# A change to a kernel

A Trainium2 kernel in raw Bass. Each change is traced through the code before it is run; then its result is given, and at the end why.

## The inputs

From the reference program:

~~~python
D_MODEL = 1024
BATCH = 1
SEQ = 512
DEPTH = 2
MEM_LEN = 256
RMS_EPS = 1e-6
POOL_GROUPS = 4
POOL_GROUP_W = D_MODEL // 16
POOL_W = POOL_GROUPS * POOL_GROUP_W
POOL_WINDOWS = (2, 4, 8, 16)
MOBA_HEADS = 4
MOBA_HD = D_MODEL // 16
MOBA_W = MOBA_HEADS * MOBA_HD
MOBA_BLOCK = 256
MOBA_TOPK = 3
MOBA_Q_CHUNK = 16
ROPE_THETA = 500000.0
ROPE_DIMS = MOBA_HD // 4
DN_HEADS = 8
DN_HD = D_MODEL // 16
DN_W = DN_HEADS * DN_HD
DN_CONV = 4
DN_CHUNK = 64
N_BRANCH = 3
OFF_POOL = 0
OFF_MOBA = OFF_POOL + POOL_W
OFF_DN_QKV = OFF_MOBA + 3 * MOBA_W
OFF_DN_BETA = OFF_DN_QKV + 3 * DN_W
OFF_DN_ALPHA = OFF_DN_BETA + DN_HEADS
OFF_DN_Z = OFF_DN_ALPHA + DN_HEADS
OFF_GATE = OFF_DN_Z + DN_W
IN_COLS = OFF_GATE + N_BRANCH * D_MODEL
XA_HEADS = 4
XA_HD = D_MODEL // 8
XA_W = XA_HEADS * XA_HD
DENSE_FF = 2816
N_EXPERTS = 8
MOE_TOPK = 2
EXPERT_FF = DENSE_FF // 2
N_DENSE = (DEPTH + 1) // 2
N_MOE = DEPTH // 2
kernel_name = "hybrid_pool_moba_gdn_moe_block"
~~~

The reference program's inputs, by name, type and shape:

~~~text
x: float32 [1, 512, 1024]
mem: float32 [1, 256, 1024]
positions: int32 [1, 512]
mix_norm_g: float32 [2, 1024]
w_in: float32 [2, 1024, 6160]
pool_w: float32 [2, 4, 64, 64]
pool_scale: float32 [2, 256]
dn_conv_w: float32 [2, 4, 1536]
dn_a_log: float32 [2, 8]
dn_dt_bias: float32 [2, 8]
dn_norm_g: float32 [2, 64]
w_up_pool: float32 [2, 256, 1024]
w_up_moba: float32 [2, 256, 1024]
w_up_dn: float32 [2, 512, 1024]
w_out: float32 [2, 1024, 1024]
xa_norm_g: float32 [2, 1024]
mem_norm_g: float32 [2, 1024]
xa_wq: float32 [2, 1024, 512]
xa_wkv: float32 [2, 1024, 1024]
xa_wo: float32 [2, 512, 1024]
ffn_norm_g: float32 [2, 1024]
dense_w_gate_up: float32 [1, 1024, 5632]
dense_w_down: float32 [1, 2816, 1024]
moe_router: float32 [1, 1024, 8]
moe_w_gate_up: float32 [1, 8, 1024, 2816]
moe_w_down: float32 [1, 8, 1408, 1024]
final_norm_g: float32 [1024]
~~~

## The kernel

This version passes the check below. Parts that the changes do not touch are left out, as marked.

~~~python
from contextlib import ExitStack
import numpy as np
import concourse.bass as bass
from concourse import mybir
F32 = mybir.dt.float32
F32R = mybir.dt.float32r
I32 = mybir.dt.int32
ALU = mybir.AluOpType
ACT = mybir.ActivationFunctionType
AX = mybir.AxisListType
P = 128
SEQ = 512
D = 1024
DEPTH = 2
MEM = 256
KT = D // P
TT = SEQ // P
RMS_EPS = 1e-6
POOL_WINDOWS = (2, 4, 8, 16)
HD = 64
PAIRS = 4
CH = 64
NC = SEQ // CH
MOBA_PAIRS = 2
XH = 4
FF = 1408
FT = FF // P
NE = 8
DENSE_PARTS = 2
UNIT = KT * P
BIG = FT * P
MIX_UNITS = 2 + 2 + MOBA_PAIRS * 2 + PAIRS * 4 + KT * 4 + KT + 4 + XH * 2 + KT // 2
LEVELS = 6
ROPE_HALF = 8
ROPE_THETA = 500000.0
NEG = -1e30
MAGIC = 12582912.0
V_MIXG, V_XAG, V_MEMG, V_FFNG, V_FING = 0, 8, 16, 24, 32
V_CONV = 40
V_POOLS = 88
V_DNG = 90
V_ALOG = 91
V_DTB = 95
V_DENSE = 99
NV = 100
C_ID, C_ONE, C_BONE, C_ROT, C_UB, C_VB = 0, 128, 256, 384, 512, 640
C_V64, C_U64, C_LOW, C_UPI, C_ID64, C_LV1 = 768, 832, 896, 960, 1024, 1088
C_LVT = 1152
C_CAUS = C_LVT + LEVELS * 64
C_CNT = C_CAUS + SEQ
C_FREQ = C_CNT + 2 * SEQ
C_RANK = C_FREQ + 1
C_EPS = C_RANK + NE
NCST = C_EPS + 1
# ... lines 55 to 92 left out
def program(nc, x_t, mem_t, pos, cst, vec, wsm, wst, wdn, out_t):
    ctx = ExitStack()
    with ctx:
        def sb(name, shape, dt=F32):
            return ctx.enter_context(nc.sbuf_tensor(name, shape, dt))
        def sem(name):
            return ctx.enter_context(nc.semaphore(name))
        X = sb("X", [P, KT, SEQ])
        h_hi = sb("h_hi", [P, KT, SEQ], F32R)
        h_lo = sb("h_lo", [P, KT, SEQ], F32R)
        C = sb("C", [P, NCST])
        vecs = sb("vecs", [P, NV])
        NSM = 2 * P + KT * 16 + KT * NE
        wsmall = sb("wsmall", [P, NSM])
        raw = sb("raw", [P, 2, BIG])
        w_hi = sb("w_hi", [P, 2, BIG], F32R)
        w_lo = sb("w_lo", [P, 2, BIG], F32R)
        ropeC = sb("ropeC", [P, SEQ])
        ropeS = sb("ropeS", [P, SEQ])
# ... lines 112 to 116 left out
        tE = sb("tE", [P, SEQ])
        B_hi = sb("B_hi", [P, FT, SEQ], F32R)
        B_lo = sb("B_lo", [P, FT, SEQ], F32R)
        AR_COLS = 11500
        with ExitStack() as same:
            def first(name, shape, dt):
                return same.enter_context(nc.sbuf_tensor(name, shape, dt))
# ... lines 124 to 128 left out
        AR = sb("AR", [P, AR_COLS])
        at = [0]
        def arena(*shape):
            n = int(np.prod(shape))
            a = AR[:, at[0]:at[0] + n]
            at[0] += n
            assert at[0] <= AR_COLS, at[0]
            if len(shape) == 2:
                return a.rearrange("p (a b) -> p a b", a=shape[0])
            if len(shape) == 3:
                return a.rearrange("p (a b c) -> p a b c", a=shape[0], b=shape[1])
            return a
        ps = ctx.enter_context(nc.psum_tensor("ps", [P, 8, SEQ], F32))
        ident = C[:, C_ID:C_ID + P]
        id64 = C[:, C_ID64:C_ID64 + CH]
        at[0] = 0
        Vt = arena(TT, 256)
        vh = arena(TT, P)
        qT = arena(SEQ)
# ... lines 148 to 163 left out
        at_cv = at[0]
        cv = arena(3, 4 + SEQ)
        end_cv, at[0] = at[0], at_cv
        XX, MT, P1 = (arena(NC, CH) for _ in range(3))
        at[0] = end_cv
        qkv = arena(3, SEQ)
        zz = arena(SEQ)
        E1, E2, A_, AT, XT = (arena(NC, CH) for _ in range(5))
        kd, kg, vb, Uu, wT, aq, oo = (arena(NC, CH) for _ in range(7))
        St = arena(CH)
        vn = arena(CH)
        ost = arena(NC)
        at[0] = 0
        cg = arena(NE, SEQ)
        lg, oh1, oh2, tt1, comb = (arena(TT, NE) for _ in range(5))
        m1, m2, m3 = (arena(TT) for _ in range(3))
        cb = arena(TT, P)
        gu = arena(SEQ)
        at[0] = 2 * KT * MEM
        xv = arena(2, XH * P)
        xvh = arena(2, P)
        xq = arena(SEQ)
        xk = arena(MEM)
        xp = arena(MEM)
        xpT = arena(2, SEQ)
        xst = arena(4)
        memx = arena(KT, MEM)
        at[0] = 0
        final = arena(KT, SEQ)
        gts = [tB, tC, tD]
        load_x = sem("load_x")
        load_mem = sem("load_mem")
        load_pos = sem("load_pos")
        load_cst = sem("load_cst")
        load_vec = sem("load_vec")
        load_sm = sem("load_sm")
        raw_full = [sem(f"raw_full{s}") for s in range(2)]
        raw_free = [sem(f"raw_free{s}") for s in range(2)]
        split_full = [sem(f"split_full{s}") for s in range(2)]
        split_free = [sem(f"split_free{s}") for s in range(2)]
        pool_own = sem("pool_own")
        act_own = sem("act_own")
        dve_own = sem("dve_own")
        acc_free = [sem(f"acc_free{s}") for s in range(2)]
        to_act = sem("to_act")
        to_dve = sem("to_dve")
        act_pe = sem("act_pe")
        dve_pe = sem("dve_pe")
        act_dve = sem("act_dve")
        dve_act = sem("dve_act")
        dve_sp = sem("dve_sp")
        store_out = sem("store_out")
        block = ctx.enter_context(nc.Block())
        @block.sync
        def _(sp):
            sp.dma_start(C[:, :], cst).then_inc(load_cst, 16)
            sp.dma_start(tA[:, :].bitcast(I32), pos.to_broadcast([P, SEQ])).then_inc(load_pos, 16)
            sp.dma_start(X[:, :, :], x_t).then_inc(load_x, 16)
            for s in range(2):
                sp.sem_inc(raw_free[s], 1)
            with sp.Fori(0, DEPTH) as lay:
                sp.wait_ge(dve_sp, 1).then_inc(dve_sp, -1)
                sp.dma_start(vecs[:, :], vec[bass.ds(lay, 1)].rearrange("a p n -> (a p) n")).then_inc(load_vec, 16)
                sp.dma_start(wsmall[:, :], wsm[bass.ds(lay, 1)].rearrange("a p n -> (a p) n")).then_inc(load_sm, 16)
                with sp.Fori(0, MIX_UNITS // 2) as i:
                    for s in range(2):
                        sp.wait_ge(raw_free[s], 1).then_inc(raw_free[s], -1)
                        sp.dma_start(raw[:, s, 0:UNIT],
                                     wst[bass.ds(lay * (MIX_UNITS + DENSE_PARTS * 2 * FT) + i * 2 + s, 1)]
                                     .rearrange("a p n -> (a p) n")).then_inc(raw_full[s], 16)
                with sp.Fori(0, lay * (NE - DENSE_PARTS) + DENSE_PARTS) as e:
                    with sp.Fori(0, FT) as i:
                        for s in range(2):
                            sp.wait_ge(raw_free[s], 1).then_inc(raw_free[s], -1)
                            sp.dma_start(raw[:, s, 0:UNIT],
                                         wst[bass.ds(lay * (MIX_UNITS + DENSE_PARTS * 2 * FT) + MIX_UNITS
                                                     + e * (2 * FT) + i * 2 + s, 1)]
                                         .rearrange("a p n -> (a p) n")).then_inc(raw_full[s], 16)
                    with sp.Fori(0, KT // 2) as i:
                        for s in range(2):
                            sp.wait_ge(raw_free[s], 1).then_inc(raw_free[s], -1)
                            sp.dma_start(raw[:, s, :],
                                         wdn[bass.ds(lay * (DENSE_PARTS * KT) + e * KT + i * 2 + s, 1)]
                                         .rearrange("a p n -> (a p) n")).then_inc(raw_full[s], 16)
            sp.wait_ge(dve_sp, 1).then_inc(dve_sp, -1)
            sp.wait_ge(dve_sp, 1).then_inc(dve_sp, -1)
            sp.dma_start(out_t, final).then_inc(store_out, 16)
            sp.wait_ge(store_out, 16)
        @block.gpsimd
        def _(pool):
            for s in range(2):
                pool.sem_inc(split_free[s], 1)
            def split(s, n):
                pool.wait_ge(raw_full[s], 16).then_inc(raw_full[s], -16)
                pool.wait_ge(split_free[s], 1).then_inc(split_free[s], -1)
                nc.gpsimd.tensor_copy(w_hi[:, s, 0:n], raw[:, s, 0:n]).then_inc(pool_own, 1)
                pool.wait_ge(pool_own, 1).then_inc(pool_own, -1)
                nc.gpsimd.tensor_tensor(w_lo[:, s, 0:n], raw[:, s, 0:n], w_hi[:, s, 0:n].bitcast(F32),
                                        ALU.subtract).then_inc(pool_own, 1)
                pool.wait_ge(pool_own, 1).then_inc(pool_own, -1)
                pool.sem_inc(raw_free[s], 1)
                pool.sem_inc(split_full[s], 1)
            with pool.Fori(0, DEPTH) as lay:
                with pool.Fori(0, MIX_UNITS // 2):
                    for s in range(2):
                        split(s, UNIT)
                with pool.Fori(0, lay * (NE - DENSE_PARTS) + DENSE_PARTS):
                    with pool.Fori(0, FT):
                        for s in range(2):
                            split(s, UNIT)
                    with pool.Fori(0, KT // 2):
                        for s in range(2):
                            split(s, BIG)
        @block.tensor
        def _(pe):
            mm = nc.tensor.matmul
            def prod3(acc, whi, wlo, xhi, xlo, start, stop):
                mm(acc, wlo, xhi, start=start, stop=False)
                mm(acc, whi, xlo, start=False, stop=False)
                return mm(acc, whi, xhi, start=False, stop=stop)
            def unit(s, hi, lo, n=SEQ, nk=KT):
                pe.wait_ge(split_full[s], 1).then_inc(split_full[s], -1)
                pe.wait_ge(acc_free[s], 1).then_inc(acc_free[s], -1)
                for k in range(nk):
                    last = prod3(ps[:, s, 0:n], w_hi[:, s, k * P:(k + 1) * P], w_lo[:, s, k * P:(k + 1) * P],
                                 hi[:, k, 0:n], lo[:, k, 0:n], k == 0, k == nk - 1)
                return last
            def sumsq(n=SEQ):
                for k in range(KT):
                    pe.wait_ge(act_pe, 1).then_inc(act_pe, -1)
                    mm(ps[:, 2, 0:n], C[:, C_ONE:C_ONE + P], (tA, tE)[k % 2][:, 0:n],
                       start=(k == 0), stop=(k == KT - 1)).then_inc(to_act, 1)
            def both(o, a, b, n):
                for h in range(2):
                    q = slice(h * HD, (h + 1) * HD)
                    last = mm(o(q), a(q), b(q), start=True, stop=True)
                return last
            def cs(n):
                return slice(n * CH, (n + 1) * CH)
            pe.wait_ge(load_cst, 16)
            for s in range(2):
                pe.sem_inc(acc_free[s], 1)
            with pe.Fori(0, DEPTH) as lay:
                pe.wait_ge(load_sm, 16).then_inc(load_sm, -16)
                sumsq()
                pe.wait_ge(dve_pe, 1).then_inc(dve_pe, -1)
                for s in range(2):
                    unit(s, h_hi, h_lo).then_inc(to_dve, 1)
                for b in range(2):
                    pe.wait_ge(dve_pe, 1).then_inc(dve_pe, -1)
                    mm(ps[:, 2 + b, :], wsmall[:, b * P:(b + 1) * P], (tB, tC)[b][:, :],
                       start=True, stop=True).then_inc(to_dve, 1)
                for s in range(2):
# ... lines 317 to 319 left out
                    for t in range(TT):
                        for k in range(4):
                            last = prod3(ps[:, 2 + t, 0:256], h_hi[:, 4 * s + k, t * P:(t + 1) * P],
                                         h_lo[:, 4 * s + k, t * P:(t + 1) * P],
                                         w_hi[:, s, k * 256:(k + 1) * 256], w_lo[:, s, k * 256:(k + 1) * 256],
                                         s == 0 and k == 0, s == 1 and k == 3)
                    last.then_inc(to_act, 1)
                pe.wait_ge(act_pe, 1).then_inc(act_pe, -1)
                with pe.Fori(0, MOBA_PAIRS):
                    for s in range(2):
# ... lines 330 to 334 left out
                    for h in range(2):
                        q = slice(h * HD, (h + 1) * HD)
                        for t in range(TT):
# ... lines 338 to 343 left out
                            last.then_inc(to_act, 1)
                            pe.wait_ge(act_pe, 1).then_inc(act_pe, -1)
                            for k in range(nk):
                                last = mm(ps[q, 5, t * P:(t + 1) * P], vh[:, k, q], pT[:, k, :],
# ... lines 348 to 355 left out
                last.then_inc(to_act, 1)
                pe.wait_ge(act_pe, 1).then_inc(act_pe, -1)
                for n in range(NC):
                    for h in range(2):
# ... lines 360 to 365 left out
                mm(ps[:, 2, 128:160], C[:, C_BONE:C_BONE + P], tok[:, 0, :], start=True, stop=True).then_inc(to_act, 1)
                pe.wait_ge(act_pe, 1).then_inc(act_pe, -1)
                with pe.Fori(0, PAIRS):
                    for u in range(4):
                        unit(u % 2, h_hi, h_lo).then_inc(to_dve if u < 3 else to_act, 1)
                    for u in range(2):
                        pe.wait_ge(act_pe, 1).then_inc(act_pe, -1)
                        mm(ps[:, 2 + u, :], C[:, C_BONE:C_BONE + P], (tA, tE)[u][:, :], start=True, stop=True).then_inc(to_act, 1)
                    pe.wait_ge(dve_pe, 1).then_inc(dve_pe, -1)
# ... lines 375 to 378 left out
                    Q, K, V = (qkv[:, i, :] for i in range(3))
# ... lines 380 to 389 left out
                    for l in range(1, LEVELS):
# ... lines 391 to 393 left out
                        last.then_inc(to_act, 1)
                        pe.wait_ge(act_pe, 1).then_inc(act_pe, -1)
                        for n in range(NC):
                            both(lambda q: ps[q, 3, cs(n)], lambda q: XT[q, n, :], lambda q: P1[q, n, :], CH)
# ... lines 398 to 403 left out
                    last.then_inc(to_act, 1)
                    pe.wait_ge(act_pe, 1).then_inc(act_pe, -1)
                    for n in range(NC):
                        both(lambda q: ps[q, 4, 0:CH], lambda q: wT[q, n, :], lambda q: St[q, :], CH).then_inc(to_dve, 1)
# ... lines 408 to 417 left out
                with pe.Fori(0, KT):
# ... lines 419 to 422 left out
                    for br, (k0, k1) in enumerate(((0, 2), (2, 4), (4, 8))):
                        for k in range(k0, k1):
                            last = prod3(ps[:, 2 + br, :], w_hi[:, 1, k * P:(k + 1) * P], w_lo[:, 1, k * P:(k + 1) * P],
                                         B_hi[:, k, :], B_lo[:, k, :], k == k0, k == k1 - 1)
                    last.then_inc(to_dve, 1)
# ... lines 428 to 435 left out
                for u in range(4):
                    s = u % 2
                    pe.wait_ge(split_full[s], 1).then_inc(split_full[s], -1)
                    for t in range(2):
                        for k in range(2):
                            last = prod3(ps[:, 4 + t, :], N_hi[:, 2 * u + k, t * P:(t + 1) * P],
                                         N_lo[:, 2 * u + k, t * P:(t + 1) * P],
                                         w_hi[:, s, k * SEQ:(k + 1) * SEQ], w_lo[:, s, k * SEQ:(k + 1) * SEQ],
                                         u == 0 and k == 0, u == 3 and k == 1)
                    last.then_inc(to_act, 1)
                pe.wait_ge(act_pe, 1).then_inc(act_pe, -1)
                with pe.Fori(0, XH):
                    unit(0, h_hi, h_lo).then_inc(to_dve, 1)
                    unit(1, N_hi, N_lo, MEM).then_inc(to_dve, 1)
                    pe.wait_ge(dve_pe, 1).then_inc(dve_pe, -1)
                    for t in range(TT):
# ... lines 452 to 455 left out
                        last.then_inc(to_act, 1)
                        pe.wait_ge(act_pe, 1).then_inc(act_pe, -1)
                    for k in range(2):
                        last = mm(ps[:, 5, :], xvh[:, k, :], xpT[:, k, :], start=(k == 0), stop=(k == 1))
                    last.then_inc(to_dve, 1)
                    pe.wait_ge(dve_pe, 1).then_inc(dve_pe, -1)
                with pe.Fori(0, KT // 4):
                    for s in range(2):
                        pe.wait_ge(split_full[s], 1).then_inc(split_full[s], -1)
                        pe.wait_ge(acc_free[s], 1).then_inc(acc_free[s], -1)
                        for j in range(2):
                            for k in range(4):
                                c = (j * 4 + k) * P
                                last = prod3(ps[:, (s, 2 + s)[j], :], w_hi[:, s, c:c + P], w_lo[:, s, c:c + P],
                                             B_hi[:, k, :], B_lo[:, k, :], k == 0, k == 3)
                        last.then_inc(to_dve, 1)
# ... lines 472 to 475 left out
                        c = 2 * P + KT * 16 + k * NE
                        for part in (h_lo, h_hi):
                            last = mm(ps[:, 4 + t, 0:NE], part[:, k, t * P:(t + 1) * P].bitcast(F32), wsmall[:, c:c + NE],
                                      start=(k == 0 and part is h_lo), stop=(k == KT - 1 and part is h_hi))
                last.then_inc(to_dve, 1)
                with pe.Fori(0, NE):
                    pe.wait_ge(dve_pe, 1).then_inc(dve_pe, -1)
                    for t in range(TT):
                        last = mm(ps[:, 3, t * P:(t + 1) * P], cb[:, t, :], ident, start=True, stop=True)
                    last.then_inc(to_dve, 1)
                pe.wait_ge(dve_pe, 1).then_inc(dve_pe, -1)
                with pe.Fori(0, lay * (NE - DENSE_PARTS) + DENSE_PARTS):
                    with pe.Fori(0, FT):
                        unit(0, h_hi, h_lo).then_inc(to_act, 1)
                        unit(1, h_hi, h_lo).then_inc(to_dve, 1)
                    pe.wait_ge(dve_pe, 1).then_inc(dve_pe, -1)
                    with pe.Fori(0, KT // 2):
                        for s in range(2):
                            unit(s, B_hi, B_lo, nk=FT).then_inc(to_dve, 1)
            sumsq()
        @block.scalar
        def _(act):
            def fn(out, in_, f, *posts, **kw):
                nc.scalar.activation(out, in_, f, **kw).then_inc(act_own, 1)
                act.wait_ge(act_own, 1).then_inc(act_own, -1)
                for p in posts:
                    act.sem_inc(p, 1)
            def rsqrt(out, in_, scale, *posts):
                fn(out, in_, ACT.Ln, scale=scale, bias=C[0:out.shape[0], C_EPS:C_EPS + 1])
                fn(out, out, ACT.Exp, *posts, scale=-0.5)
            def norm(src, n=SEQ):
                for k in range(KT):
                    if k >= 2:
                        act.wait_ge(to_act, 1).then_inc(to_act, -1)
                    fn((tA, tE)[k % 2][:, 0:n], src[:, k, 0:n], ACT.Square, act_pe)
                for _ in range(2):
                    act.wait_ge(to_act, 1).then_inc(to_act, -1)
                rsqrt(rinv[:, 0:n], ps[:, 2, 0:n], 1.0 / D, act_dve)
            act.wait_ge(load_cst, 16)
            act.wait_ge(load_x, 16)
            for t in (ropeC, ropeS):
                act.wait_ge(dve_act, 1).then_inc(dve_act, -1)
                fn(t[:, :], t[:, :], ACT.Sin, act_dve)
            with act.Fori(0, DEPTH) as lay:
                act.wait_ge(dve_act, 1).then_inc(dve_act, -1)
                norm(X)
                for s in range(2):
                    act.wait_ge(to_act, 1).then_inc(to_act, -1)
                    act.sem_inc(split_free[s], 1)
                fn(Vt, ps[:, 2:6, 0:256], ACT.Copy, act_pe)
                with act.Fori(0, MOBA_PAIRS):
                    for h in range(2):
                        for t in range(TT):
                            nk = t + 1
                            act.wait_ge(dve_act, 1).then_inc(dve_act, -1)
                            fn(pr[:, 0:nk * P], sc[:, 0:nk * P], ACT.Exp, act_dve, bias=stat[:, 0:1], accum_out=stat[:, 1:2])
                            act.wait_ge(to_act, 1).then_inc(to_act, -1)
                            fn(pT[:, 0:nk, :].rearrange("p a b -> p (a b)"), ps[:, 4, 0:nk * P], ACT.Copy, act_pe)
                act.wait_ge(to_act, 1).then_inc(to_act, -1)
                fn(baT[0:16, :], ps[0:16, 2, :], ACT.Copy, act_pe)
                act.wait_ge(dve_act, 1).then_inc(dve_act, -1)
                fn(spl[:, 0], spl[:, 0], ACT.Exp)
                fn(spl[:, 0], spl[:, 0], ACT.Ln, bias=C[:, C_ONE:C_ONE + 1])
                fn(ealog, vecs[:, V_ALOG:V_ALOG + PAIRS], ACT.Exp)
                fn(spl[:, 1], ba[:, 0], ACT.Exp, act_dve, scale=-1.0)
                act.wait_ge(to_act, 1).then_inc(to_act, -1)
                fn(tok[:, 3, :], ps[:, 2, 0:32], ACT.Exp)
                fn(tok[:, 4, :], ps[:, 2, 64:96], ACT.Exp)
                fn(tok[:, 5, :], ps[:, 2, 128:160], ACT.Exp, act_pe, act_dve)
                with act.Fori(0, PAIRS):
                    for u in range(3):
                        act.wait_ge(dve_act, 1).then_inc(dve_act, -1)
                        fn(qkv[:, u, :], (tB, tC, tD)[u][:, :], ACT.Silu)
                        if u < 2:
                            fn((tA, tE)[u][:, :], qkv[:, u, :], ACT.Square, act_pe)
                    act.wait_ge(to_act, 1).then_inc(to_act, -1)
                    act.sem_inc(split_free[1], 1)
                    fn(zz, ps[:, 1, :], ACT.Silu, acc_free[1])
                    for u in range(2):
                        act.wait_ge(to_act, 1).then_inc(to_act, -1)
                        rsqrt((tA, tE)[u][:, :], ps[:, 2 + u, :], 1.0, act_dve)
                    act.wait_ge(to_act, 1).then_inc(to_act, -1)
                    fn(E1.rearrange("p a b -> p (a b)"), ps[:, 4, :], ACT.Exp)
                    fn(E2.rearrange("p a b -> p (a b)"), ps[:, 5, :], ACT.Exp, act_dve)
                    for l in range(1, LEVELS):
                        act.wait_ge(to_act, 1).then_inc(to_act, -1)
                        fn(P1.rearrange("p a b -> p (a b)"), ps[:, 2, :], ACT.Copy, act_pe)
                    act.wait_ge(to_act, 1).then_inc(to_act, -1)
                    fn(Uu.rearrange("p a b -> p (a b)"), ps[:, 2, :], ACT.Copy)
                    fn(wT.rearrange("p a b -> p (a b)"), ps[:, 3, :], ACT.Copy, act_pe)
                    act.wait_ge(dve_act, 1).then_inc(dve_act, -1)
                    rsqrt(ost, ost, 1.0 / HD, act_dve)
                with act.Fori(0, KT):
                    act.wait_ge(dve_act, 1).then_inc(dve_act, -1)
                    for b, s in enumerate((0, 1, 0)):
                        act.wait_ge(to_act, 1).then_inc(to_act, -1)
                        act.sem_inc(split_free[s], 1)
                        fn(gts[b][:, :], ps[:, s, :], ACT.Sigmoid, acc_free[s], act_dve)
                act.wait_ge(dve_act, 1).then_inc(dve_act, -1)
                act.wait_ge(dve_act, 1).then_inc(dve_act, -1)
                act.dma_start(memx, mem_t).then_inc(load_mem, 16)
                norm(X)
                act.wait_ge(load_mem, 16).then_inc(load_mem, -16)
                norm(memx, MEM)
                for u in range(4):
                    act.wait_ge(to_act, 1).then_inc(to_act, -1)
                    act.sem_inc(split_free[u % 2], 1)
                fn(xv, ps[:, 4:6, :], ACT.Copy, act_pe)
                with act.Fori(0, XH):
                    for t in range(TT):
                        act.wait_ge(dve_act, 1).then_inc(dve_act, -1)
                        fn(xp, ps[:, 3, 0:MEM], ACT.Exp, act_dve, bias=xst[:, 0:1], scale=float(P) ** -0.5,
                           accum_out=xst[:, 1:2])
                        act.wait_ge(to_act, 1).then_inc(to_act, -1)
                        fn(xpT[:, :, t * P:(t + 1) * P], ps[:, 4, 0:MEM].rearrange("p (a b) -> p a b", a=2), ACT.Copy, act_pe)
                act.wait_ge(dve_act, 1).then_inc(dve_act, -1)
                norm(X)
                act.wait_ge(dve_act, 1).then_inc(dve_act, -1)
                fn(m3, m3, ACT.Exp, act_dve)
                with act.Fori(0, lay * (NE - DENSE_PARTS) + DENSE_PARTS):
                    with act.Fori(0, FT):
                        act.wait_ge(to_act, 1).then_inc(to_act, -1)
                        act.sem_inc(split_free[0], 1)
                        act.wait_ge(dve_act, 1).then_inc(dve_act, -1)
                        fn(gu, ps[:, 0, :], ACT.Silu, acc_free[0], act_dve)
                act.wait_ge(dve_act, 1).then_inc(dve_act, -1)
            act.wait_ge(dve_act, 1).then_inc(dve_act, -1)
            norm(X)
        @block.vector
        def _(dve):
            V = nc.vector
            def v(ins, *posts):
                ins.then_inc(dve_own, 1)
                dve.wait_ge(dve_own, 1).then_inc(dve_own, -1)
                for p in posts:
                    dve.sem_inc(p, 1)
            def parts(src, hi, lo, *posts):
                v(V.tensor_copy(hi, src))
                v(V.tensor_tensor(lo, src, hi.bitcast(F32), ALU.subtract), *posts)
            def tile_of(t, i):
                return t[:, bass.ds(i, 1), :].rearrange("p a n -> p (a n)")
            def norm(src, g, hi, lo, n=SEQ):
                dve.wait_ge(act_dve, 1).then_inc(act_dve, -1)
                for k in range(KT):
                    tmp = (tB, tC)[k % 2][:, 0:n]
                    v(V.scalar_tensor_tensor(out=tmp, in0=src[:, k, 0:n], scalar=vecs[:, g + k:g + k + 1],
                                             in1=rinv[:, 0:n], op0=ALU.mult, op1=ALU.mult))
                    parts(tmp, hi[:, k, 0:n], lo[:, k, 0:n])
                dve.sem_inc(dve_pe, 1)
            def rows(col, w):
                return C[:, None, col:col + w].to_broadcast([P, NC, w])
            def chan(i):
                return tk[:, i, :, None].to_broadcast([P, NC, CH])
            dve.wait_ge(load_cst, 16)
            dve.wait_ge(load_pos, 16)
            v(V.tensor_copy(tB[:, :], tA[:, :].bitcast(I32)))
            v(V.tensor_scalar(tB[:, :], tB[:, :], C[:, C_FREQ:C_FREQ + 1], None, ALU.mult))
            v(V.tensor_scalar(tC[:, :], tB[:, :], float(1 / (2 * np.pi)), MAGIC, ALU.mult, ALU.add))
            v(V.tensor_scalar(tC[:, :], tC[:, :], MAGIC, None, ALU.subtract))
            c1 = 6.28125
            c2 = float(np.float32(np.round((2 * np.pi - c1) * 2 ** 22) / 2 ** 22))
            c3 = float(2 * np.pi - c1 - c2)
            for c in (c1, c2, c3):
                v(V.scalar_tensor_tensor(out=tB[:, :], in0=tC[:, :], scalar=-c, in1=tB[:, :], op0=ALU.mult, op1=ALU.add))
            v(V.tensor_scalar(tC[:, :], tB[:, :], float(np.pi / 2), None, ALU.add))
            v(V.tensor_scalar(tD[:, :], tC[:, :], float(np.pi), -2 * float(np.pi), ALU.is_gt, ALU.mult))
            v(V.tensor_tensor(tC[:, :], tC[:, :], tD[:, :], ALU.add))
            for t, src in ((ropeC, tC), (ropeS, tB)):
                v(V.tensor_scalar(t[:, :], src[:, :], 3.14159, -3.14159, ALU.min, ALU.max), dve_act)
            for _ in range(2):
                dve.wait_ge(act_dve, 1).then_inc(act_dve, -1)
            dve.sem_inc(dve_act, 1)
            dve.sem_inc(dve_sp, 1)
            with dve.Fori(0, DEPTH) as lay:
                dve.wait_ge(load_vec, 16).then_inc(load_vec, -16)
                norm(X, V_MIXG, h_hi, h_lo)
                for b in range(2):
                    v(V.memset(px[b][:, 0:16], 0.0))
                    v(V.memset(pw[b][:, 0:16], 0.0))
                    dve.wait_ge(to_dve, 1).then_inc(to_dve, -1)
                    dve.sem_inc(split_free[b], 1)
                    v(V.tensor_copy(px[b][:, 16:], ps[:, b, :]), acc_free[b])
                def shifted(o, i, sh, rows=slice(0, P)):
                    v(V.tensor_tensor(o[rows, :], i[rows, 16:], i[rows, 16 - sh:16 + SEQ - sh], ALU.add))
                lo_half, hi_half = slice(0, HD), slice(HD, P)
                for b, out in ((0, tB), (1, tC)):
                    shifted(pw[0][:, 16:], px[b], 1)
                    if b == 1:
                        shifted(pw[1][:, 16:], pw[0], 2)
                        shifted(pw[0][:, 16:], pw[1], 4)
                    v(V.tensor_copy(out[lo_half, :], pw[0][lo_half, 16:]))
                    shifted(out[:, :], pw[0], (2, 8)[b], hi_half)
                    v(V.tensor_tensor(out[:, :], out[:, :], C[:, C_CNT + b * SEQ:C_CNT + (b + 1) * SEQ], ALU.mult))
                    v(V.tensor_tensor(out[:, :], out[:, :], px[b][:, 16:], ALU.subtract), dve_pe)
                for b in range(2):
                    dve.wait_ge(to_dve, 1).then_inc(to_dve, -1)
                    v(V.tensor_scalar(tD[:, :], ps[:, 2 + b, :], vecs[:, V_POOLS + b:V_POOLS + b + 1], None, ALU.mult))
                    parts(tD[:, :], B_hi[:, b, :], B_lo[:, b, :])
                dve.sem_inc(dve_pe, 1)
                with dve.Fori(0, MOBA_PAIRS) as j:
                    for s in range(2):
                        dve.wait_ge(to_dve, 1).then_inc(to_dve, -1)
                        dve.sem_inc(split_free[s], 1)
                        v(V.tensor_copy((qT, kT)[s], ps[:, s, :]), acc_free[s], dve_pe)
                    for s in range(2):
                        dve.wait_ge(to_dve, 1).then_inc(to_dve, -1)
                        x = (qT, kT)[s]
                        v(V.tensor_tensor(tB[:, :], ps[:, 2 + s, :], ropeS[:, :], ALU.mult))
                        v(V.tensor_tensor(x, x, ropeC[:, :], ALU.mult))
                        v(V.tensor_tensor(x, x, tB[:, :], ALU.add))
                    v(V.tensor_copy(vh, Vt[:, :, bass.ds(j * P, P)]), dve_pe)
                    for h in range(2):
                        for t in range(TT):
# ... lines 689 to 715 left out
                with dve.Fori(0, PAIRS) as j:
# ... lines 717 to 722 left out
                    for u in range(3):
                        dve.wait_ge(to_dve, 1).then_inc(to_dve, -1)
                        dve.sem_inc(split_free[u % 2], 1)
                        v(V.tensor_copy(cv[:, u, 4:], ps[:, u % 2, :]), acc_free[u % 2])
                        y = (tB, tC, tD)[u][:, :]
# ... lines 728 to 743 left out
                    def bank(b):
                        return ps[:, b, :].rearrange("p (a b) -> p a b", a=NC)
# ... lines 746 to 782 left out
                with dve.Fori(0, KT) as n:
                    dve.wait_ge(to_dve, 1).then_inc(to_dve, -1)
                    dve.sem_inc(split_free[1], 1)
                    for b in range(3):
                        dve.wait_ge(act_dve, 1).then_inc(act_dve, -1)
# ... lines 788 to 791 left out
                with dve.Fori(0, KT // 2) as i:
                    for s in range(2):
                        dve.wait_ge(to_dve, 1).then_inc(to_dve, -1)
                        dve.sem_inc(split_free[s], 1)
                        x = tile_of(X, i * 2 + s)
                        v(V.tensor_tensor(x, x, ps[:, s, :], ALU.add), acc_free[s])
# ... lines 798 to 800 left out
                with dve.Fori(0, XH) as h:
                    dve.wait_ge(to_dve, 1).then_inc(to_dve, -1)
                    dve.sem_inc(split_free[0], 1)
                    v(V.tensor_copy(xq, ps[:, 0, :]), acc_free[0])
                    dve.wait_ge(to_dve, 1).then_inc(to_dve, -1)
                    dve.sem_inc(split_free[1], 1)
                    v(V.tensor_copy(xk, ps[:, 1, 0:MEM]), acc_free[1])
                    v(V.tensor_copy(xvh, xv[:, :, bass.ds(h * P, P)]), dve_pe)
                    for t in range(TT):
                        dve.wait_ge(to_dve, 1).then_inc(to_dve, -1)
# ... lines 811 to 817 left out
                with dve.Fori(0, KT // 4) as i:
                    for s in range(2):
                        dve.wait_ge(to_dve, 1).then_inc(to_dve, -1)
                        dve.sem_inc(split_free[s], 1)
                        for jj in range(2):
                            x = tile_of(X, i * 4 + 2 * s + jj)
# ... lines 824 to 829 left out
                def spread(m):
                    return m[:, :, None].to_broadcast([P, TT, NE])
                def best(m, oh):
                    v(V.tensor_reduce(m, lg, AX.X, ALU.max))
                    v(V.tensor_tensor(tt1, lg, spread(m), ALU.is_ge))
                    v(V.tensor_tensor(tt1, tt1, rank, ALU.mult))
                    v(V.tensor_reduce(m3, tt1, AX.X, ALU.max))
                    v(V.tensor_tensor(oh, tt1, spread(m3), ALU.is_ge))
# ... lines 838 to 856 left out
                with dve.Fori(0, lay * (NE - DENSE_PARTS) + DENSE_PARTS) as e:
                    with dve.Fori(0, FT) as i:
                        dve.wait_ge(act_dve, 1).then_inc(act_dve, -1)
                        dve.wait_ge(to_dve, 1).then_inc(to_dve, -1)
                        dve.sem_inc(split_free[1], 1)
                        v(V.tensor_tensor(tB[:, :], gu, ps[:, 1, :], ALU.mult), acc_free[1], dve_act)
                        v(V.tensor_tensor(tB[:, :], tB[:, :], tile_of(cg, e), ALU.mult))
                        parts(tB[:, :], tile_of(B_hi, i), tile_of(B_lo, i))
                    dve.sem_inc(dve_pe, 1)
                    with dve.Fori(0, KT // 2) as i:
                        for s in range(2):
                            dve.wait_ge(to_dve, 1).then_inc(to_dve, -1)
                            dve.sem_inc(split_free[s], 1)
                            x = tile_of(X, i * 2 + s)
                            v(V.tensor_tensor(x, x, ps[:, s, :], ALU.add), acc_free[s])
                dve.sem_inc(dve_act, 1)
                dve.sem_inc(dve_sp, 1)
            dve.wait_ge(act_dve, 1).then_inc(act_dve, -1)
            for k in range(KT):
                v(V.scalar_tensor_tensor(out=final[:, k, :], in0=X[:, k, :],
                                         scalar=vecs[:, V_FING + k:V_FING + k + 1],
                                         in1=rinv[:, :], op0=ALU.mult, op1=ALU.mult))
            dve.sem_inc(dve_sp, 1)
def by_partition(w):
    return w.reshape(w.shape[0] // P, P, w.shape[1]).transpose(1, 0, 2)
def tiles(w, n_out):
    a = by_partition(w)
    k, n = a.shape[1], w.shape[1]
    a = a.reshape(P, k, n // (P * n_out), n_out, P).transpose(2, 0, 3, 1, 4)
    return a.reshape(n // (P * n_out), P, n_out * k * P)
def rows_first(w, k):
    a = by_partition(w)
    n = w.shape[1]
    return a.reshape(P, a.shape[1] // k, k, n).transpose(1, 0, 2, 3).reshape(-1, P, k * n)
# ... lines 891 to 909 left out
def ffn_streams(w_gate_up, w_down, e):
    ff = w_gate_up.shape[1] // 2
    c = slice(e * FF, (e + 1) * FF)
    gate, up = tiles(w_gate_up[:, 0:ff][:, c], 1), tiles(w_gate_up[:, ff:][:, c], 1)
    return [x[j:j + 1] for j in range(FT) for x in (gate, up)], tiles(w_down[c], 1)
def kernel(**inputs):
    import concourse.bacc as bacc
# ... lines 917 to 945 left out
    arrays = {
# ... lines 947 to 951 left out
        "wsm": small,
        "wst": np.concatenate(stream, axis=0),
        "wdn": np.concatenate(down, axis=0),
    }
    arrays = {k: np.ascontiguousarray(v) for k, v in arrays.items()}
    args = [nc.dram_tensor(k, v.shape, mybir.dt.from_np(v.dtype), kind="ExternalInput").ap() for k, v in arrays.items()]
    out = nc.dram_tensor("out_t", (P, KT, SEQ), F32, kind="ExternalOutput").ap()
# ... lines 959 to 963 left out
~~~

## The check

Each version is built for the chip and then run in the instruction-level simulator with its race detector on. The run must end, and the outputs must be finite and agree with the reference within bounds. A version can fail by a data race, a semaphore race, a deadlock, NaN or inf, wrong values, a read of memory that it has not written, or a refusal by the build. The simulator fills memory that was never written with NaN and refuses most reads of bytes that still belong to an earlier tile.

## Change 1, to the kernel above

~~~diff
--- before.py
+++ after.py
@@ -199,6 +199,7 @@
         load_sm = sem("load_sm")
         raw_full = [sem(f"raw_full{s}") for s in range(2)]
         raw_free = [sem(f"raw_free{s}") for s in range(2)]
+        hi_full = [sem(f"hi_full{s}") for s in range(2)]
         split_full = [sem(f"split_full{s}") for s in range(2)]
         split_free = [sem(f"split_free{s}") for s in range(2)]
         pool_own = sem("pool_own")
@@ -245,19 +246,17 @@
                             sp.dma_start(raw[:, s, :],
                                          wdn[bass.ds(lay * (DENSE_PARTS * KT) + e * KT + i * 2 + s, 1)]
                                          .rearrange("a p n -> (a p) n")).then_inc(raw_full[s], 16)
+            for s in range(2):
+                sp.wait_ge(raw_free[s], 1).then_inc(raw_free[s], -1)
+                sp.dma_start(raw[:, s, 0:UNIT], wst[0:1].rearrange("a p n -> (a p) n")).then_inc(raw_full[s], 16)
             sp.wait_ge(dve_sp, 1).then_inc(dve_sp, -1)
             sp.wait_ge(dve_sp, 1).then_inc(dve_sp, -1)
             sp.dma_start(out_t, final).then_inc(store_out, 16)
             sp.wait_ge(store_out, 16)
         @block.gpsimd
         def _(pool):
-            for s in range(2):
-                pool.sem_inc(split_free[s], 1)
-            def split(s, n):
-                pool.wait_ge(raw_full[s], 16).then_inc(raw_full[s], -16)
-                pool.wait_ge(split_free[s], 1).then_inc(split_free[s], -1)
-                nc.gpsimd.tensor_copy(w_hi[:, s, 0:n], raw[:, s, 0:n]).then_inc(pool_own, 1)
-                pool.wait_ge(pool_own, 1).then_inc(pool_own, -1)
+            def rest(s, n):
+                pool.wait_ge(hi_full[s], 1).then_inc(hi_full[s], -1)
                 nc.gpsimd.tensor_tensor(w_lo[:, s, 0:n], raw[:, s, 0:n], w_hi[:, s, 0:n].bitcast(F32),
                                         ALU.subtract).then_inc(pool_own, 1)
                 pool.wait_ge(pool_own, 1).then_inc(pool_own, -1)
@@ -266,14 +265,14 @@
             with pool.Fori(0, DEPTH) as lay:
                 with pool.Fori(0, MIX_UNITS // 2):
                     for s in range(2):
-                        split(s, UNIT)
+                        rest(s, UNIT)
                 with pool.Fori(0, lay * (NE - DENSE_PARTS) + DENSE_PARTS):
                     with pool.Fori(0, FT):
                         for s in range(2):
-                            split(s, UNIT)
+                            rest(s, UNIT)
                     with pool.Fori(0, KT // 2):
                         for s in range(2):
-                            split(s, BIG)
+                            rest(s, BIG)
         @block.tensor
         def _(pe):
             mm = nc.tensor.matmul
@@ -511,7 +510,15 @@
                 for _ in range(2):
                     act.wait_ge(to_act, 1).then_inc(to_act, -1)
                 rsqrt(rinv[:, 0:n], ps[:, 2, 0:n], 1.0 / D, act_dve)
+            def high(s, n=UNIT):
+                act.wait_ge(raw_full[s], 16).then_inc(raw_full[s], -16)
+                act.wait_ge(split_free[s], 1).then_inc(split_free[s], -1)
+                nc.scalar.activation(w_hi[:, s, 0:n], raw[:, s, 0:n], ACT.Copy).then_inc(hi_full[s], 1)
+            for s in range(2):
+                act.sem_inc(split_free[s], 1)
             act.wait_ge(load_cst, 16)
+            for s in range(2):
+                high(s)
             act.wait_ge(load_x, 16)
             for t in (ropeC, ropeS):
                 act.wait_ge(dve_act, 1).then_inc(dve_act, -1)
@@ -520,10 +527,16 @@
                 act.wait_ge(dve_act, 1).then_inc(dve_act, -1)
                 norm(X)
                 for s in range(2):
+                    high(s)
+                for s in range(2):
                     act.wait_ge(to_act, 1).then_inc(to_act, -1)
                     act.sem_inc(split_free[s], 1)
-                fn(Vt, ps[:, 2:6, 0:256], ACT.Copy, act_pe)
+                    if s == 1:
+                        fn(Vt, ps[:, 2:6, 0:256], ACT.Copy, act_pe)
+                    high(s)
                 with act.Fori(0, MOBA_PAIRS):
+                    for s in range(2):
+                        high(s)
                     for h in range(2):
                         for t in range(TT):
                             nk = t + 1
@@ -544,6 +557,7 @@
                 fn(tok[:, 5, :], ps[:, 2, 128:160], ACT.Exp, act_pe, act_dve)
                 with act.Fori(0, PAIRS):
                     for u in range(3):
+                        high(u % 2)
                         act.wait_ge(dve_act, 1).then_inc(dve_act, -1)
                         fn(qkv[:, u, :], (tB, tC, tD)[u][:, :], ACT.Silu)
                         if u < 2:
@@ -551,6 +565,7 @@
                     act.wait_ge(to_act, 1).then_inc(to_act, -1)
                     act.sem_inc(split_free[1], 1)
                     fn(zz, ps[:, 1, :], ACT.Silu, acc_free[1])
+                    high(1)
                     for u in range(2):
                         act.wait_ge(to_act, 1).then_inc(to_act, -1)
                         rsqrt((tA, tE)[u][:, :], ps[:, 2 + u, :], 1.0, act_dve)
@@ -571,6 +586,11 @@
                         act.wait_ge(to_act, 1).then_inc(to_act, -1)
                         act.sem_inc(split_free[s], 1)
                         fn(gts[b][:, :], ps[:, s, :], ACT.Sigmoid, acc_free[s], act_dve)
+                        high(s)
+                    high(1)
+                with act.Fori(0, KT // 2):
+                    for s in range(2):
+                        high(s)
                 act.wait_ge(dve_act, 1).then_inc(dve_act, -1)
                 act.wait_ge(dve_act, 1).then_inc(dve_act, -1)
                 act.dma_start(memx, mem_t).then_inc(load_mem, 16)
@@ -580,24 +600,41 @@
                 for u in range(4):
                     act.wait_ge(to_act, 1).then_inc(to_act, -1)
                     act.sem_inc(split_free[u % 2], 1)
-                fn(xv, ps[:, 4:6, :], ACT.Copy, act_pe)
+                    if u == 3:
+                        fn(xv, ps[:, 4:6, :], ACT.Copy, act_pe)
+                    high(u % 2)
                 with act.Fori(0, XH):
+                    for s in range(2):
+                        high(s)
                     for t in range(TT):
                         act.wait_ge(dve_act, 1).then_inc(dve_act, -1)
                         fn(xp, ps[:, 3, 0:MEM], ACT.Exp, act_dve, bias=xst[:, 0:1], scale=float(P) ** -0.5,
                            accum_out=xst[:, 1:2])
                         act.wait_ge(to_act, 1).then_inc(to_act, -1)
                         fn(xpT[:, :, t * P:(t + 1) * P], ps[:, 4, 0:MEM].rearrange("p (a b) -> p a b", a=2), ACT.Copy, act_pe)
+                with act.Fori(0, KT // 4):
+                    for s in range(2):
+                        high(s)
                 act.wait_ge(dve_act, 1).then_inc(dve_act, -1)
                 norm(X)
                 act.wait_ge(dve_act, 1).then_inc(dve_act, -1)
                 fn(m3, m3, ACT.Exp, act_dve)
                 with act.Fori(0, lay * (NE - DENSE_PARTS) + DENSE_PARTS):
-                    with act.Fori(0, FT):
+                    def hidden(n):
                         act.wait_ge(to_act, 1).then_inc(to_act, -1)
                         act.sem_inc(split_free[0], 1)
                         act.wait_ge(dve_act, 1).then_inc(dve_act, -1)
                         fn(gu, ps[:, 0, :], ACT.Silu, acc_free[0], act_dve)
+                        for s in range(2):
+                            high(s, n)
+                    with act.Fori(0, FT - 1):
+                        hidden(UNIT)
+                    hidden(BIG)
+                    with act.Fori(0, KT // 2 - 1):
+                        for s in range(2):
+                            high(s, BIG)
+                    for s in range(2):
+                        high(s, UNIT)
                 act.wait_ge(dve_act, 1).then_inc(dve_act, -1)
             act.wait_ge(dve_act, 1).then_inc(dve_act, -1)
             norm(X)
@@ -626,6 +663,7 @@
                 return C[:, None, col:col + w].to_broadcast([P, NC, w])
             def chan(i):
                 return tk[:, i, :, None].to_broadcast([P, NC, CH])
+            dve.sem_inc(dve_sp, 1)
             dve.wait_ge(load_cst, 16)
             dve.wait_ge(load_pos, 16)
             v(V.tensor_copy(tB[:, :], tA[:, :].bitcast(I32)))
@@ -645,7 +683,6 @@
             for _ in range(2):
                 dve.wait_ge(act_dve, 1).then_inc(act_dve, -1)
             dve.sem_inc(dve_act, 1)
-            dve.sem_inc(dve_sp, 1)
             with dve.Fori(0, DEPTH) as lay:
                 dve.wait_ge(load_vec, 16).then_inc(load_vec, -16)
                 norm(X, V_MIXG, h_hi, h_lo)
~~~

### Trace

1. Hunks in order.
(a) Adds semaphores `hi_full[0..1]`.
(b) `sp` gains two tail loads of `wst[0:1]` into `raw[:, s, 0:UNIT]`, gated by `raw_free[s]` and posting `raw_full[s]`.
(c) `pool` loses the initial `split_free` increments, the waits on `raw_full` and `split_free`, and the `w_hi` copy. `rest` waits on `hi_full[s]`, then subtracts into `w_lo`.
(d) The three `pool` call sites change name, with the same sizes.
(e) `act` gains `high(s, n)`, the initial `split_free` increments and a prologue of two `high` calls before `load_x`.
(f) `act` gains `high` calls at the norm, `Vt`, MOBA, PAIRS, KT, KT//2, memory, XH, KT//4 and FFN places.
(g) `dve.sem_inc(dve_sp, 1)` moves to the head of `dve`.

2. Do the counts agree? `MIX_UNITS` = 2+2+4+16+32+8+4+8+4 = 80. The `high` calls of one layer before the FFN are 2 after the norm, 2 at `Vt`, 2·2 MOBA, 4·4 PAIRS, 8·4 KT, 4·2, 4, 4·2 XH and 2·2, which is 80. One FFN part has 10·2 + 2 + 3·2 + 2 = 30, against 22 + 8 on `sp` and `pool`. The prologue adds two, and `sp` adds two at the tail. `raw_full` is produced and consumed equally.

3. Do the sizes match under the shift by two? The prologue takes mix units 0 and 1. The 80 mix calls take mix units 2 to 79 and FFN units 0 and 1, all UNIT (1024). Ten `hidden(UNIT)` take FFN units 2 to 21. `hidden(BIG)` takes down units 0 and 1, three trips take 2 to 7, all BIG (1408), and the last two take the next part's UNITs. `pool` is unshifted and follows 22 UNIT, 8 BIG. Every `high(s, BIG)` reads a slot that `raw[:, s, :]` filled whole, so no column is unwritten. The slots alternate 0,1 throughout, including PAIRS (0,1,0, then 1) and KT (0,1,0, then `high(1)`).

4. Can `w_hi`, `w_lo` or `raw` be overwritten under a reader? `high` waits on `split_free[s]`, which after the initial increments is given after a `to_dve` or `to_act` wait that a matmul's completion posts, so PE has finished both halves. `pool` writes `w_lo` only after `hi_full[s]`, posted by the activation itself. The Trainium skill's PSUM page says that an increment attached to an engine instruction fires on completion. `raw_free[s]` follows the subtraction and, through `hi_full`, the ACT read. PE sees `w_hi` through `hi_full`, then `split_full`. Each access is ordered.

5. `high` does not wait on its own completion. Does a neighbour on `act` touch the same bytes? The following `fn` calls write `qkv`, `tA`, `xp`, `gu` and others, never `w_hi` or `raw`. The next `high` on that slot comes after `pool` and PE consumed the earlier one.

6. Semaphore order. `raw_full[s]` 0→16→0: the next DMA waits for `raw_free`, which follows ACT's decrement. `hi_full[s]` 0→1→0: the next post follows PE's use, which follows `pool`'s decrement. `split_free[s]`: after `act`'s initial increments, its incrementers are `dve` and `act`, at fixed units, each after PE used a slot that ACT had already claimed. At the end `hi_full[s]` stays 1, with no later wait.

7. Start: does the prologue deadlock? `act` blocks on `raw_full[0]`, `sp` needs `dve_sp`, and `dve` now gives it first, before the rope steps that need `act`. With the increment in its old place the cycle would close; the moved line opens it. `dve_sp` totals 1+2+1 = 4 against 2+2 = 4. The early load of `vecs` and `wsmall` overwrites nothing in use.

8. First section: `high(0)`, `high(1)` after the norm need units 0 and 1 released. PE runs on the prologue weights, and `dve` releases after `to_dve`, with `rinv` already posted. At `Vt`, `act` releases slot 0 and refills it, then slot 1; the `Vt` copy and its `act_pe` precede the second `high`. In MOBA the calls stand before the softmax waits, and `dve` releases both slots before it enters the `h`,`t` loop.

9. PAIRS: `high(0)` at u=0 needs `dve`'s release of Q, `high(1)` at u=1 that of K, `high(0)` at u=2 that of V. The release is made right after `to_dve`, before the convolution. The fourth unit was filled at u=1, so PE reaches its `to_act`; `act` releases slot 1 itself and refills. Part of `dve`'s loop is left out; nothing printed adds a wait on a later ACT step.

10. KT: gates 0, 1, 2 are released by `act`, and each refills (gate 2, branch unit, next gate 0). The trailing `high(1)` waits for `dve`'s release after the branch product, which precedes the three `act_dve` waits, already fed by the sigmoids. At n=7 it takes output unit 1. In KT//2 `dve` releases from `to_dve` alone. Memory, XH and KT//4 behave alike; the `xv` copy precedes the last memory `high`.

11. FFN: in `hidden`, `high(1)` needs `dve`'s release of the up unit, after `act_dve`, posted by the Silu just before. BIG calls need only `dve`'s releases of down units. At the end of layer 0 the last two `high` calls wait for next-layer loads, which wait on `dve_sp`; `dve` posts it after the down units without needing `act`. At the end of layer 1 the two tail loads feed them, gated by `pool`'s `raw_free`. Without those loads `act` would never reach the last norm.

12. Operand legality: ACT reads and writes SBUF, and an ACTIVATE is fp32 inside. `ACT.Copy` into an `F32R` tile converts on output, and `w_lo` is formed from the stored `w_hi`, so the pair still sums to `raw`. The Trainium skill does not say how F32R is rounded by ACT.

13. Nothing found fails. The riskiest new access is the last pair of `high` calls per layer, closed at the end of layer 0 by the next-layer loads behind the `dve_sp` that `dve` posts after the down units, and at the end of layer 1 by the `wst[0:1]` tail loads. Residual doubt lies in the left-out `dve` lines and the F32R output. The forecast is a run that ends with the same values.

Verdict before the run: it passes the check (chance of passing: 87 in 100).

### Result

The version passed the check.

## Why change 1 passed

A near version deadlocked:

~~~text
DeadlockException: Deadlock detected!
simulate(): machine quiescent with 5 timeline(s) still parked — deadlock:
  Core 0: ACT waits for SP, SP waits for DVE, DVE waits for ACT.
  The program has branches, so an instruction said to be still to come may never run.
  Core 0: ACT is stuck at I-1854 (EventSemaphore, just before kernel.py:516): raw_full0 (Sem106) is 0 and must be >= 16. SP I-89 (DMACopy, kernel.py:232) would add 16, but comes 10 instructions after I-62, where SP is stuck; 3 more instructions would add to it.
[cut]
~~~

From that version to this one:

~~~diff
--- before.py
+++ after.py
@@ -664,4 +664,5 @@
             def chan(i):
                 return tk[:, i, :, None].to_broadcast([P, NC, CH])
+            dve.sem_inc(dve_sp, 1)
             dve.wait_ge(load_cst, 16)
             dve.wait_ge(load_pos, 16)
@@ -683,5 +684,4 @@
                 dve.wait_ge(act_dve, 1).then_inc(act_dve, -1)
             dve.sem_inc(dve_act, 1)
-            dve.sem_inc(dve_sp, 1)
             with dve.Fori(0, DEPTH) as lay:
                 dve.wait_ge(load_vec, 16).then_inc(load_vec, -16)
~~~

The riskiest place is the start. `act` now runs `high(0)` and `high(1)` before the two `ACT.Sin` calls, and each waits `act.wait_ge(raw_full[s], 16)`. `sp` issues those loads only inside its layer loop, behind `sp.wait_ge(dve_sp, 1)`.

In the near version `dve` gave that increment only after both rope waits on `act_dve`, which the `Sin` calls post. So ACT needed SP, SP needed DVE and DVE needed ACT. The message prints this cycle: ACT stuck with `raw_full0` at 0, while the load I-89 that would add 16 lies 10 instructions beyond I-62, where SP is stuck. That SP's wait is the `dve_sp` one, and DVE's the `act_dve` one, is likely from the code.

`dve.sem_inc(dve_sp, 1)` at the head of `dve` depends on nothing, so the first loads go out. Giving it early is harmless. It allows the first fill of `vecs` and `wsmall`, whose reads still come behind the waits on `load_vec` and `load_sm`, and the first layer's weight loads, which `raw_free` still gates. The total is unchanged: 1 + 2 + 1 = 4 increments against 2 + 2 = 4 waits.

The other end is closed by the two `wst[0:1]` loads, which feed the last two `high` calls. The deciding rule, that a wait must not precede on its own queue the work its producer needs, comes from the code and the message.

The trace in hindsight. The forecast was right. Step 7 decided it: it named the ACT, SP, DVE cycle and the moved increment that opens it, which the near version's message confirms. The recounts hold: 80 mix units per layer, 30 calls per FFN part, 4 `dve_sp` increments against 4 waits.

One sentence of step 11 is too wide: the two BIG calls in `hidden(BIG)` need `act`'s own release of the gate unit and `dve`'s release of the up unit, and of the BIG calls only those after them need releases of down units.

Step 9 rested on left-out `dve` lines, and step 10 passes over left-out `pe` lines in the KT loop. The simulator pass settles both for the simulator. It also settles step 12's F32R doubt as far as the build accepts the ACT output and the values stay within bounds. How ACT rounds F32R on a chip is not run.

To carry over. When a weight-preparation step moves onto an engine that also does setup work, trace the first trip: check that the semaphore releasing its first load is not given only after that engine's later setup. Then check that the prefetch's extra calls at the end still have loads to feed them.
